# A change to a kernel

A Trainium2 kernel in Tile. Each change is traced through the code before it is run; then its result is given, and at the end why.

## The inputs

From the reference program:

~~~python
D_MODEL = 2048
BATCH = 1
SEQ = 256
DEPTH = 1
ATTN_WIDTH = D_MODEL // 2
HEAD_DIM = 64
N_DIFF_HEADS = ATTN_WIDTH // (2 * HEAD_DIM)
SSM_WIDTH = D_MODEL // 2
SSM_GROUP = 16
N_SSM_GROUPS = SSM_WIDTH // SSM_GROUP
SSM_STATE = 64
D_FF = -(-8 * D_MODEL // (3 * 256)) * 256
IN_COLS = 3 * ATTN_WIDTH + SSM_WIDTH + 2 * D_MODEL
Q_BLOCK = 128
EPS = 1e-6
DT_MIN = 1e-3
DT_MAX = 1e-1
NEG_INF = -1e30
kernel_name = "hybrid_diffattn_s5_gated_block"
_first_inputs = setup_inputs
_narrow_inputs = setup_inputs
~~~

The reference program's inputs, by name, type and shape:

~~~text
x: float32 [1, 256, 2048]
w_in: float32 [1, 2048, 8192]
lambda_q1: float32 [1, 64]
lambda_k1: float32 [1, 64]
lambda_q2: float32 [1, 64]
lambda_k2: float32 [1, 64]
subln_w: float32 [1, 128]
ssm_a_re: float32 [1, 64, 64]
ssm_a_im: float32 [1, 64, 64]
ssm_log_dt: float32 [1, 64]
ssm_b_re: float32 [1, 64, 64, 16]
ssm_b_im: float32 [1, 64, 64, 16]
ssm_c_re: float32 [1, 64, 16, 64]
ssm_c_im: float32 [1, 64, 16, 64]
ssm_d: float32 [1, 64, 16]
w_glu: float32 [1, 1024, 1024]
b_glu: float32 [1, 1024]
w_attn_branch: float32 [1, 1024, 2048]
w_ssm_branch: float32 [1, 1024, 2048]
w_out: float32 [1, 2048, 2048]
norm_mix_pre: float32 [1, 2048]
norm_mix_post: float32 [1, 2048]
w_ffn_gate: float32 [1, 2048, 5632]
w_ffn_up: float32 [1, 2048, 5632]
w_ffn_down: float32 [1, 5632, 2048]
norm_ffn_pre: float32 [1, 2048]
norm_ffn_post: float32 [1, 2048]
~~~

## The kernel

This version passes the check below. Parts that the changes do not touch are left out, as marked.

~~~python
import math
from contextlib import ExitStack
import concourse.bass as bass
import concourse.tile as tile
from concourse import mybir
from concourse.masks import make_identity
from concourse._compat import with_exitstack
F32 = mybir.dt.float32
F32R = mybir.dt.float32r
BF16 = mybir.dt.bfloat16
I32 = mybir.dt.int32
AF = mybir.ActivationFunctionType
ALU = mybir.AluOpType
AX = mybir.AxisListType
PSUM = bass.MemoryType.PSUM
P = 128
S = 256
DM = 2048
AW = 1024
DFF = 5632
NH = 8
NG = 8
EPS = 1e-6
LAM_INIT = 0.8 - 0.6 * math.exp(0.0)
BG, PL = 1.35, False
WARM = 26
WARM2 = 11
PIN = 1
DEBUG = {}
class InOrder:
    def __init__(self, tc, engine, pin):
        self.tc, self.engine, self.pin = tc, engine, pin
    def __getattr__(self, name):
        f = getattr(self.engine, name)
        def call(*a, **kw):
            ins = f(*a, **kw)
            return self.tc.keep_in_program_order(ins) if self.pin[0] else ins
        return call
class Block:
    def __init__(self, name, nk, load, lhs, evac, order=None, pre=None, post=None,
                 budget=0.0, pool_lo=False, alloc=None, mm=None, ensure=None):
        self.name, self.nk, self.load, self.lhs, self.evac = name, nk, load, lhs, evac
        self.order, self.pre, self.post, self.budget = order, pre, post, budget
        self.pool_lo, self.alloc, self.mm, self.ensure = pool_lo, alloc, mm, ensure
def bank_order(nk, head=1, tail=2):
    steps = []
    banks = [(t, c) for t in range(2) for c in range(2)]
    if head:
        steps.append([(k, t, c) for t, c in banks for k in range(head)])
    for k in range(head, nk - tail):
        steps.append([(k, t, c) for t, c in banks])
    if tail:
        steps.append([(k, t, c) for t, c in banks for k in range(nk - tail, nk)])
    return steps
def token_order(nk, head=0, tail=0):
    steps = []
    if head:
        for t in range(2):
            for k in range(head):
                steps.append([(k, t, c) for c in range(2)])
    else:
        steps.append([(0, t, c) for t in range(2) for c in range(2)])
        head = 1
    for k in range(head, nk - tail):
        steps.append([(k, t, c) for t in range(2) for c in range(2)])
    for t in range(2):
        if tail:
            for c in range(2):
                steps.append([(k, t, c) for k in range(nk - tail, nk)])
    return steps
@with_exitstack
def hybrid_block_kernel(
# ... lines 73 to 78 left out
):
    nc = tc.nc
    pin = [True]
    V, A, T = (InOrder(tc, e, pin) for e in (nc.vector, nc.scalar, nc.tensor))
    G = nc.gpsimd
    def dbg(name, ap):
        if name in DEBUG:
            d = DEBUG[name]
            nc.sync.dma_start(d, ap.bitcast(F32) if ap.dtype == F32R else ap)
    x, out = x[0], out[0]
    w_in, w_glu, w_wa, w_ws, w_out = w_in[0], w_glu[0], w_attn_branch[0], w_ssm_branch[0], w_out[0]
    w_g, w_u, w_d = w_ffn_gate[0], w_ffn_up[0], w_ffn_down[0]
    const = ctx.enter_context(tc.tile_pool(name="const", bufs=1))
    tpool = ctx.enter_context(tc.tile_pool(name="tpool", bufs=2))
    b8 = ctx.enter_context(tc.tile_pool(name="b8", bufs=6))
    acc_pool = ctx.enter_context(tc.tile_pool(name="acc", bufs=4, space=PSUM))
    side_pool = ctx.enter_context(tc.tile_pool(name="side", bufs=2, space=PSUM))
    ring = ctx.enter_context(tc.tile_pool(name="ring", bufs=1))
    gap = ctx.enter_context(tc.tile_pool(name="gap", bufs=1))
    phase = ctx.enter_context(ExitStack())
    mixp = phase.enter_context(tc.tile_pool(name="mixp", bufs=1))
    late = {}
    uid = [0]
    def nm(s):
        uid[0] += 1
        return f"{s}_{uid[0]}"
    def side():
        return side_pool.tile([P, 512], F32, tag="side", name=nm("side"))
    def side2():
        return side_pool.tile([P, 2, 512], F32, tag="side2", name=nm("side2"), bufs=1)
    cyc = dict(n=0, t=None)
    def side4():
        cyc["n"] += 1
        if cyc["n"] % 4 == 3:
            cyc["t"] = side2()
        return side() if cyc["n"] % 4 in (1, 2) else cyc["t"][:, 1 if cyc["n"] % 4 == 0 else 0, :]
    def big8(dtype=F32, shape=(P, 2048)):
        return b8.tile(list(shape), dtype, tag="b8", name=nm("b8"))
    def small(shape, tag, dtype=F32, bufs=1, pool=None):
        return (pool or mixp).tile(list(shape), dtype, tag=tag, name=nm(tag), bufs=bufs)
    class Scratch:
        def __init__(self, pieces):
            self.t = pieces
            self.at = [0] * len(pieces)
            self.tags = {}
        def tile(self, shape, dtype=F32, tag=None, name=None, bufs=1):
            n = 1
            for d in shape[1:]:
                n *= d
            key = (tag, n)
            if tag is None or key not in self.tags:
                i = next(i for i, a in enumerate(self.at) if a + n <= self.t[i].shape[1])
                self.tags[key] = (i, self.at[i])
                self.at[i] += n
            i, a = self.tags[key]
            v = self.t[i][:shape[0], a:a + n]
            if len(shape) == 3:
                v = v.rearrange("p (a b) -> p a b", a=shape[1])
            return v
    ga = gap.tile([P, 2, 2, 1024], F32, name="ga")
    flat = []
    state = dict(loaded=0, split=0)
    raws, his, los = {}, {}, {}
    def do_load(i):
        blk, k = flat[i]
        if late.get("ffn") and i % 8 in (4, 6):
            r = big8(shape=(P, 2, 1024))
            blk.load(k, r)
            raws[i], raws[i + 1] = r[:, 0, :], r[:, 1, :]
            return 2
        r = ring.tile([P, 1, 1024], F32, tag="raw", name=nm("raw"), bufs=4)
        blk.load(k, r)
        raws[i] = r[:, 0, :]
        return 1
    def do_split(i):
        blk, k = flat[i]
        if late and i % 5 >= 3:
            h = late["pool"].tile([P, 1024], F32R, tag="hi", name=nm("hi"), bufs=2)
            l = late["pool"].tile([P, 1024], F32R, tag="lo", name=nm("lo"), bufs=2)
        else:
            h = ring.tile([P, 1024], F32R, tag="hi", name=nm("hi"), bufs=3)
            l = ring.tile([P, 1024], F32R, tag="lo", name=nm("lo"), bufs=3)
        if i == 0:
            first_split(h, l, raws.pop(0))
            his[i], los[i] = h, l
            return
        if blk.ensure:
            blk.ensure(k)
        A.copy(h, raws[i])
        (G if blk.pool_lo and k % 4 == 3 else V).tensor_tensor(l, raws[i], h.bitcast(F32), op=ALU.subtract)
        his[i], los[i] = h, l
        del raws[i]
    def ensure(i):
        hi_i = min(i + (4 if late else 2 if i else 1), len(flat) - 1)
        while state["loaded"] <= min(hi_i + (8 if late.get("ffn") else 4), len(flat) - 1):
            state["loaded"] += do_load(state["loaded"])
        while state["split"] <= hi_i:
            do_split(state["split"])
            state["split"] += 1
    tasks = []
    def pump(budget):
        was, pin[0] = pin[0], False
        while budget > 0 and tasks:
            try:
                r = next(tasks[0][1])
                if r == "switch":
                    tasks.append(tasks.pop(0))
                else:
                    budget -= r
            except StopIteration:
                tasks.pop(0)
        pin[0] = was
        return budget
    carry = [0.0]
    def drain(name):
        while any(n == name for n, _ in tasks):
            try:
                if next(tasks[0][1]) == "switch":
                    tasks.append(tasks.pop(0))
            except StopIteration:
                tasks.pop(0)
    def run_block(blk, base):
        if blk.pre:
            blk.pre()
        accs = blk.alloc() if blk.alloc else {
            (t, c): acc_pool.tile([P, 512], F32, tag="acc", name=nm("acc"))
            for t in range(2) for c in range(2)}
        left = {}
        for st in blk.order:
            for k, t, c in st:
                left[(k, t, c)] = 1
        seen = {}
        total = {}
        for st in blk.order:
            for m in st:
                key = blk.akey(m) if hasattr(blk, "akey") else (m[1], m[2])
                total[key] = total.get(key, 0) + 1
        queued = []
        for st in blk.order:
            ensure(base + max(m[0] for m in st))
            for m in st:
                k, t, c = m
                key = blk.akey(m) if hasattr(blk, "akey") else (t, c)
                n = seen.get(key, 0)
                seen[key] = n + 1
                first, last = n == 0, n + 1 == total[key]
                h, l = his[base + k], los[base + k]
                if base == 0 and k < 3:
                    queued.append((accs[key], blk.lhs(k, t), h, l, slice(c * 512, c * 512 + 512), first, k))
                elif blk.mm:
                    blk.mm(m, accs, h, l, first, last)
                else:
                    xh, xl = blk.lhs(k, t)
                    ps = accs[key]
                    cs = slice(c * 512, c * 512 + 512)
                    T.matmul(ps, xh, h[:, cs], start=first, stop=False)
                    T.matmul(ps, xh, l[:, cs], start=False, stop=False)
                    T.matmul(ps, xl, h[:, cs], start=False, stop=last)
                if last:
                    blk.evac(key, accs)
            queued.sort(key=lambda q: (q[6], q[4].start))
            for n in range(3):
                for ps, x2, h, l, cs, first, _ in queued:
                    T.matmul(ps, x2[n // 2], (l if n == 1 else h)[:, cs], start=first and n == 0, stop=False)
            if base == 0 and st[0][0] == PIN:
                pin[0] = False
            queued.clear()
            carry[0] += blk.budget * len(st) / 4.0
            carry[0] = min(pump(carry[0]), blk.budget) if tasks else 0.0
        for k in range(blk.nk):
            his.pop(base + k, None)
            los.pop(base + k, None)
        if blk.post:
            blk.post()
    def load_std(w, col):
        def f(k, r):
            nc.sync.dma_start(
                r, w[k * P:(k + r.shape[1]) * P, col:col + 1024].rearrange("(a p) c -> p a c", p=P))
        return f
    ident = const.tile([P, P], F32, name="ident")
    make_identity(nc, ident)
    identb = const.tile([P, P], BF16, name="identb")
    maskb = const.tile([P, P], BF16, name="maskb")
    half = const.tile([P, 4], F32, name="half")
    G.memset(half, -0.5)
    def transpose(dst, src, rows=P):
        T.transpose(dst, src, ident[:rows, :rows])
    xT_h = tpool.tile([P, 16, S], F32R, tag="T16", name="xT_h")
    xT_l = tpool.tile([P, 16, S], F32R, tag="T16", name="xT_l")
    xn = [big8(), big8()]
    wrow = const.tile([16, P], F32, name="wrow")
    A.dma_start(wrow, norm_mix_pre[0].rearrange("(a p) -> a p", p=P))
    prow = const.tile([96, P], F32, name="prow")
    r0 = 0
    rows = []
    for ap, n in ((norm_ffn_pre[0].rearrange("(a p) -> a p", p=P), 16),
# ... lines 275 to 277 left out
                  (ssm_a_im[0].rearrange("(a g) p -> a (g p)", g=2), 32)):
        rows.append((ap, r0, n))
        r0 += n
    def load_x(cb):
        for t in range(2):
            nc.sync.dma_start(xn[t][:, cb * 512:cb * 512 + 512],
                              x[t * P:(t + 1) * P, cb * 512:cb * 512 + 512])
    def load_x0(cc):
        for t in range(2):
            nc.sync.dma_start(xn[t][:, cc:cc + 256], x[t * P:(t + 1) * P, cc:cc + 256])
    load_x0(0)
    warm = big8(BF16, (P, P))
    V.memset(warm, 0.0)
    def warm_up(n):
        for _ in range(n):
            T.matmul(wps[:, :P], warm, warm, start=True, stop=True)
    wps = side()
    warm_up(WARM)
    wmix = const.tile([P, 16], F32, name="wmix")
# ... lines 297 to 299 left out
    par = const.tile([P, 96], F32, name="par")
    wffn, bglu, dT, are, aim = (par[:, a:b] for a, b in ((0, 16), (16, 24), (24, 32), (32, 64), (64, 96)))
    ssx = const.tile([P, 2, 4], F32, name="ssx")
    def x_transposes(kk):
        ps = side4()
        for j in range(2):
            for t in range(2):
                k = 2 * kk + j
                transpose(ps[:, j * S + t * P:j * S + t * P + P], xn[t][:, k * P:(k + 1) * P])
        return ps
    def x_hi(k, ps):
        c = k % 2 * S
        A.activation(xT_h[:, k, :], ps[:, c:c + S], AF.Identity, scale=wmix[:, k:k + 1])
    def x_lo(k, ps):
        c = k % 2 * S
        V.scalar_tensor_tensor(xT_l[:, k, :], ps[:, c:c + S], wmix[:, k:k + 1],
                               xT_h[:, k, :].bitcast(F32), op0=ALU.mult, op1=ALU.subtract)
    def x_piece(kk):
        ps = x_transposes(kk)
        for k in (2 * kk, 2 * kk + 1):
            x_hi(k, ps)
            x_lo(k, ps)
    def make_rstd(ss, n, tag, inv):
        ms = const.tile([P, n], F32, name=nm(tag + "m"))
        V.tensor_scalar(ms, ss, inv, EPS, op0=ALU.mult, op1=ALU.add)
        r = const.tile([P, n], F32, name=nm(tag))
        G.tensor_tensor(r, ms, half[:, :n], op=ALU.pow)
        return r
    hold = {}
    def x_norm(i):
        if 0 <= i < 8:
            t, cb = i % 2, i // 2
            tc.keep_in_program_order(A.activation(
                small([P, 512], "prob", bufs=3), xn[t][:, cb * 512:cb * 512 + 512], AF.Square,
                accum_out=ssx[:, t, cb:cb + 1]))
        if i == 7:
            tot = const.tile([P, 2], F32, name="ssxt")
            V.tensor_reduce(tot, ssx, axis=AX.X, op=ALU.add)
            hold["rstd"] = make_rstd(tot, 2, "rstdx", 1.0 / DM)
    def dve_exp(dst, src, n, pool):
        M = 12582912.0 + 127.0
        t = {k: pool.tile([P, n], F32, tag=f"ex{k}", name=nm("ex")) for k in "xkrp"}
        V.tensor_scalar(t["x"], src, -87.0, 89.0, op0=ALU.max, op1=ALU.min)
        V.tensor_scalar(t["k"], t["x"], 1.4426950408889634, M, op0=ALU.mult, op1=ALU.add)
        V.tensor_scalar(t["p"], t["k"], M, None, op0=ALU.subtract)
# ... lines 345 to 351 left out
    def dve_sincos(s_out, c_out, th, n, pool):
        M = 12582912.0
        t = {k: pool.tile([P, n], F32, tag=f"sc{k}", name=nm("sc")) for k in "qnzsca"}
        q, nn, z, s, c, a = (t[k] for k in "qnzsca")
        V.tensor_scalar(q, th, 2.0 / math.pi, M, op0=ALU.mult, op1=ALU.add)
        V.tensor_scalar(nn, q, M, None, op0=ALU.subtract)
        hp = math.pi / 2
        import struct
        def trunc(v, bits):
            f = struct.unpack("<I", struct.pack("<f", v))[0]
            f &= ~((1 << (24 - bits)) - 1)
            return struct.unpack("<f", struct.pack("<I", f))[0]
# ... lines 364 to 369 left out
        V.tensor_tensor(z, a, a, op=ALU.mult)
# ... lines 371 to 375 left out
        V.scalar_tensor_tensor(s, s, 1.0, a, op0=ALU.add, op1=ALU.mult)
# ... lines 377 to 380 left out
        V.tensor_scalar(c, c, 1.0, None, op0=ALU.add)
        yield 0.35 * 6
        V.tensor_scalar(q.bitcast(I32), q.bitcast(I32), 3, None, op0=ALU.bitwise_and)
        V.tensor_copy(nn, q.bitcast(I32))
        V.tensor_scalar(a, nn, 2.0, None, op0=ALU.is_equal)
        V.scalar_tensor_tensor(a, nn, 0.0, a, op0=ALU.is_equal, op1=ALU.subtract)
        V.tensor_scalar(z, nn, 3.0, None, op0=ALU.is_equal)
        V.scalar_tensor_tensor(z, nn, 1.0, z, op0=ALU.is_equal, op1=ALU.subtract)
        yield 0.35 * 6
        V.tensor_tensor(q, s, z, op=ALU.mult)
        V.tensor_tensor(nn, c, a, op=ALU.mult)
        V.tensor_tensor(c_out, nn, q, op=ALU.subtract)
        V.tensor_tensor(q, s, a, op=ALU.mult)
        V.tensor_tensor(nn, c, z, op=ALU.mult)
        V.tensor_tensor(s_out, q, nn, op=ALU.add)
        yield 0.35 * 6
    def prep():
        V.tensor_copy(identb, ident)
        G.memset(maskb, 0.0)
        G.affine_select(out=maskb, in_=maskb, pattern=[[-1, P]], compare_op=ALU.is_ge,
                        fill=-1e30, base=0, channel_multiplier=1)
        fl = lambda t_: t_.rearrange("p a b -> p (a b)")
        pp = Scratch([ga.rearrange("p a b c -> p (a b c)"), fl(small([P, 4, S], "sre")), fl(small([P, 4, S], "sim"))])
        braw = [big8(shape=(32, 2048)) for _ in range(2)]
        for ap, r, n in rows:
            G.dma_start(prow[r:r + n, :], ap)
        for t_, ap in zip(braw, (ssm_b_re, ssm_b_im)):
            G.dma_start(t_, ap[0].rearrange("(a g) p h -> a (g p h)", g=2))
        cn = [mixp.tile([P, NG, 64], F32, name=nm("cn")) for _ in range(2)]
        for t_, ap in zip(cn, (ssm_c_re, ssm_c_im)):
            G.dma_start(t_, ap[0].rearrange("(a g) h p -> (g h) a p", g=8))
        ldt = pp.tile([32, 2], F32, name="ldt")
        G.dma_start(ldt, ssm_log_dt[0].rearrange("(a g) -> a g", g=2))
        lamv = pp.tile([P, 4, 64], F32, name="lamv")
        for j, ap in enumerate((lambda_q1, lambda_k1, lambda_q2, lambda_k2)):
            G.dma_start(lamv[:, j, :], ap.partition_broadcast(P) if False else ap.broadcast_to([P, 64]))
        subw = const.tile([P, P], F32, name="subw")
        G.dma_start(subw, subln_w.broadcast_to([P, P]))
# ... lines 419 to 422 left out
        ldx = pp.tile([32, 2, 64], F32, name="ldx")
# ... lines 424 to 426 left out
        e_in = pp.tile([P, 34], F32, name="e_in")
        V.tensor_copy(e_in[:, 0:32], ps[:, :32])
        lm = pp.tile([P, 2, 64], F32, name="lm")
        V.tensor_tensor(lm, lamv[:, 0:4:2, :], lamv[:, 1:4:2, :], op=ALU.mult)
        V.tensor_reduce(e_in[:, 32:34], lm, axis=AX.X, op=ALU.add)
        e1 = pp.tile([P, 34], F32, name="e1")
        dve_exp(e1, e_in, 34, pp)
        yield 2.0
        nlam = const.tile([P, 1], F32, name="nlam")
        V.tensor_tensor(nlam, e1[:, 33:34], e1[:, 32:33], op=ALU.subtract)
        V.tensor_scalar(nlam, nlam, LAM_INIT, None, op0=ALU.subtract)
# ... lines 438 to 441 left out
        adt = pp.tile([P, 32], F32, name="adt")
        V.tensor_tensor(adt, are, dt, op=ALU.mult)
        rr = mixp.tile([P, 32], F32, name="rr")
# ... lines 445 to 447 left out
        th = pp.tile([P, 8, 32], F32, name="th")
# ... lines 449 to 452 left out
        sn = pp.tile([P, 8, 32], F32, name="sn")
        cs = pp.tile([P, 8, 32], F32, name="cs")
        fl = lambda t_: t_.rearrange("p a b -> p (a b)")
        yield from dve_sincos(fl(sn), fl(cs), fl(th), 256, pp)
        w = [pp.tile([P, 32], F32, name=nm("cw")) for _ in range(6)]
# ... lines 458 to 460 left out
        V.tensor_tensor(w[2], are, are, op=ALU.mult)
        V.tensor_tensor(w[3], aim, aim, op=ALU.mult)
        V.tensor_tensor(w[2], w[2], w[3], op=ALU.add)
        V.reciprocal(w[2], w[2])
        V.tensor_tensor(w[3], w[0], are, op=ALU.mult)
        V.tensor_tensor(w[4], w[1], aim, op=ALU.mult)
        V.tensor_tensor(w[3], w[3], w[4], op=ALU.add)
        V.tensor_tensor(w[3], w[3], w[2], op=ALU.mult)
        V.tensor_tensor(w[4], w[1], are, op=ALU.mult)
        V.tensor_tensor(w[5], w[0], aim, op=ALU.mult)
        V.tensor_tensor(w[4], w[4], w[5], op=ALU.subtract)
        V.tensor_tensor(w[4], w[4], w[2], op=ALU.mult)
# ... lines 473 to 475 left out
        for t_ in braw:
            ps = side()
            for h in range(16):
                transpose(ps[:, h * 32:(h + 1) * 32],
                          t_.rearrange("a (q h) -> a h q", h=16)[:, h, :], 32)
            bps.append(ps.rearrange("p (h a) -> p h a", h=16))
            yield 0.5
        bb = [mixp.tile([P, 32, 16], F32, name=nm("bb")) for _ in range(2)]
        bc = lambda c_: c_.unsqueeze(1).broadcast_to([P, 16, 32])
        tmp = [pp.tile([P, 16, 32], F32, name=nm("bt")) for _ in range(2)]
        for o, (c0, c1, op) in enumerate(((cre, cim, ALU.subtract), (cim, cre, ALU.add))):
            V.tensor_tensor(tmp[0], bps[0], bc(c0), op=ALU.mult)
            V.tensor_tensor(tmp[1], bps[1], bc(c1), op=ALU.mult)
# ... lines 489 to 491 left out
        for base in (0, 4):
            c_ = mixp.tile([P, 32, 16], F32, name=nm("tabc"))
            s_ = mixp.tile([P, 32, 16], F32, name=nm("tabs"))
            G.memset(c_[:, :, 0:1], 1.0)
            G.memset(s_[:, :, 0:1], 0.0)
            t1 = pp.tile([P, 32, 8], F32, tag="tt1", name=nm("tt1"))
            t2 = pp.tile([P, 32, 8], F32, tag="tt2", name=nm("tt2"))
            for l in range(4):
                n = 1 << l
                pc = cs[:, base + l, :].unsqueeze(2).broadcast_to([P, 32, n])
                ps_ = sn[:, base + l, :].unsqueeze(2).broadcast_to([P, 32, n])
                G.tensor_tensor(t1[:, :, :n], c_[:, :, :n], pc, op=ALU.mult)
                G.tensor_tensor(t2[:, :, :n], s_[:, :, :n], ps_, op=ALU.mult)
# ... lines 505 to 507 left out
                G.tensor_tensor(s_[:, :, n:2 * n], t1[:, :, :n], t2[:, :, :n], op=ALU.add)
            tabs.append((c_, s_))
            yield 0.2
        dbg("bb_re", bb[0]); dbg("bb_im", bb[1]); dbg("rr", rr)
        hold.update(bb=bb, tabs=tabs, cn=cn)
        blkB, blkC = [], []
        for i in range(2):
            blkB.append([mixp.tile([P, 4, 32], F32, name=nm("blkB")) for _ in range(2)])
            blkC.append([mixp.tile([P, 4, 32], F32, name=nm("blkC")) for _ in range(2)])
            for t_ in blkB[i] + blkC[i]:
                G.memset(t_, 0.0)
        hold.update(blkB=blkB, blkC=blkC)
        yield 0.1
    def table(hh):
        (cb, sb), (ca, sa) = hold["tabs"]
        sl = slice(2 * hh, 2 * hh + 2)
        tcs = small([P, 2, 16, 16], "tabC", bufs=2)
# ... lines 525 to 528 left out
        G.tensor_tensor(tcs, hi(ca), lo(cb), op=ALU.mult)
        G.tensor_tensor(t2, hi(sa), lo(sb), op=ALU.mult)
        G.tensor_tensor(tcs, tcs, t2, op=ALU.subtract)
        G.tensor_tensor(tss, hi(sa), lo(cb), op=ALU.mult)
# ... lines 533 to 536 left out
    def ssm():
# ... lines 538 to 550 left out
        def finish(g, bC, sre, sim):
            yp = side()
            for o, st in enumerate((sre, sim)):
                for j in range(4):
                    T.matmul(yp[32 * j:32 * j + 32, :S], bC[o][:, j, :], st[:, j, :],
                             start=(o == 0), stop=(o == 1), skip_group_check=True)
            V.scalar_tensor_tensor(uT[:, g, :], uT[:, g, :], dT[:, g:g + 1], yp[:, :S],
                                   op0=ALU.mult, op1=ALU.add)
# ... lines 559 to 588 left out
        def bu_mm(hf):
            uh, ul, bh, bl, _ = hold["grp"]
            bu = side2()
            for o in range(2):
                for bx, ux, n in ((bh, uh, 0), (bl, uh, 1), (bh, ul, 2)):
                    for jj in range(2):
                        j = 2 * hf + jj
                        rsl = slice(32 * j, 32 * j + 32)
                        T.matmul(bu[:, jj, o * S:(o + 1) * S], bx[rsl, o, :], ux[rsl, :],
                                 start=(o == 0 and n == 0), stop=(n == 2), skip_group_check=True)
            return bu
# ... lines 600 to 658 left out
        for k in range(8):
            A.copy(y1h[:, k, :], uT[:, k, :])
            V.tensor_tensor(y1l[:, k, :], uT[:, k, :], y1h[:, k, :].bitcast(F32), op=ALU.subtract)
            yield 0.4
        dbg("yT", uT)
    def attn():
        q, k, v = hold["q"], hold["k"], hold["v"]
        yh = big8(F32R, (P, 8, S))
        yl = big8(F32R, (P, 8, S))
        hold["ya"] = (yh, yl)
        live = {}
        def s_qk(h):
            ps = side()
            for i, src in enumerate((q, k)):
                for t in range(2):
                    transpose(ps[:, i * S + t * P:i * S + t * P + P],
                              src[:, t * 1024 + h * P:t * 1024 + (h + 1) * P])
            qk = small([P, 2, S], "qk")
            A.copy(qk.rearrange("p a b -> p (a b)"), ps)
            live["qk", h] = qk
            yield 0.1
        off = (0, 256)
        def s_soft(h):
            qk = live.pop(("qk", h))
            ps = side2()
            sc = [ps[:, :, 0:P], ps[:, :, P:3 * P]]
            for t in range(2):
                n = (t + 1) * P
                for c in range(2):
                    cr = slice(64 * c, 64 * c + 64)
                    T.matmul(sc[t][:, c, :], qk[cr, 0, t * P:(t + 1) * P], qk[cr, 1, 0:n],
                             start=(t == 0), stop=False, skip_group_check=True)
            for t in range(2):
                for c in range(2):
                    T.matmul(sc[t][:, c, t * P:t * P + P], identb, maskb,
                             start=False, stop=(t == 1), skip_group_check=True)
            mx = small([P, 2, 2], "mx", bufs=2)
            for t in range(2):
                V.tensor_reduce(mx[:, t, :], sc[t], axis=AX.X, op=ALU.max)
            nmx = small([P, 2, 2], "nmx", bufs=2)
            V.tensor_scalar(nmx, mx, -0.125, None, op0=ALU.mult)
# ... lines 700 to 702 left out
            for t in range(2):
                n = (t + 1) * P
                for c in range(2):
                    A.activation(p_[:, off[t] + c * n:off[t] + (c + 1) * n], sc[t][:, c, :],
                                 AF.Exp, bias=nmx[:, t, c:c + 1], scale=0.125,
                                 accum_out=sm[:, t, c:c + 1])
            live["p", h] = p_
            live["sm", h] = sm
            yield 0.2
        def s_a(h):
            p_, sm = live["p", h], live.pop(("sm", h))
            rs = small([P, 2, 2], "rs", bufs=2)
            V.reciprocal(rs, sm)
            V.tensor_tensor(rs[:, :, 1], rs[:, :, 1], hold["nlam"].broadcast_to([P, 2]), op=ALU.mult)
            for t in range(2):
                n = (t + 1) * P
                p0, p1 = (p_[:, off[t] + c * n:off[t] + (c + 1) * n] for c in range(2))
                V.tensor_scalar(p1, p1, rs[:, t, 1:2], None, op0=ALU.mult)
                V.scalar_tensor_tensor(p0, p0, rs[:, t, 0:1], p1, op0=ALU.mult, op1=ALU.add)
            yield 0.9
        def s_at(h):
            p_ = live.pop(("p", h))
            ps = side()
            for i, (t, kt) in enumerate(((0, 0), (1, 0), (1, 1))):
                transpose(ps[:, i * P:(i + 1) * P], p_[:, off[t] + kt * P:off[t] + (kt + 1) * P])
            aT = small([P, 384], "aT", bufs=2)
            A.copy(aT, ps[:, :384])
            live["aT", h] = aT
            yield 0.1
        def s_pv(h):
            aT = live.pop(("aT", h))
            ps = side()
            vv = lambda kt: v[:, kt * 1024 + h * P:kt * 1024 + (h + 1) * P]
            T.matmul(ps[:, 0:P], aT[:, 0:P], vv(0), start=True, stop=False, skip_group_check=True)
            T.matmul(ps[:, P:2 * P], aT[:, P:2 * P], vv(0), start=False, stop=False, skip_group_check=True)
            T.matmul(ps[:, P:2 * P], aT[:, 2 * P:3 * P], vv(1), start=False, stop=True, skip_group_check=True)
            ss = small([P, 2], "oss", bufs=2)
            o = small([P, 2, P], "o", bufs=3)
            V.tensor_copy(o.rearrange("p a b -> p (a b)"), ps[:, :S])
            for t in range(2):
                A.activation(ps[:, t * P:(t + 1) * P], o[:, t, :], AF.Square, accum_out=ss[:, t:t + 1])
            ms = small([P, 2], "oms", bufs=2)
            V.tensor_scalar(ms, ss, 1.0 / P, EPS, op0=ALU.mult, op1=ALU.add)
# ... lines 746 to 749 left out
        def s_o(h):
            o, ro = live["o", h]
            for t in range(2):
                V.scalar_tensor_tensor(o[:, t, :], o[:, t, :], ro[:, t:t + 1], hold["subw"],
                                       op0=ALU.mult, op1=ALU.mult)
            yield 0.4
        def s_out(h):
            o, _ = live.pop(("o", h))
            ps = side()
            for t in range(2):
                transpose(ps[:, t * P:(t + 1) * P], o[:, t, :])
            A.copy(yh[:, h, :], ps[:, :S])
            V.tensor_tensor(yl[:, h, :], ps[:, :S], yh[:, h, :].bitcast(F32), op=ALU.subtract)
            yield 0.4
        stages = (s_qk, s_soft, s_a, s_at, s_pv, s_o, s_out)
        for w in range(NH + len(stages) - 1):
            for i in reversed(range(len(stages))):
                if 0 <= w - i < NH:
                    yield from stages[i](w - i)
    def lhs_of(th, tl):
        def f(k, t):
            return th[:, k, t * P:(t + 1) * P], tl[:, k, t * P:(t + 1) * P]
        return f
    eng = [0]
    def scaled_copy(dst, src, sc):
        eng[0] += 1
        if eng[0] % 4:
            A.activation(dst, src, AF.Copy, scale=sc)
        else:
            V.tensor_scalar(dst, src, sc, None, op0=ALU.mult)
    def proj_evac(name):
        def f(key, accs):
            t, c = key
            if name not in hold:
                hold[name] = big8()
            scaled_copy(hold[name][:, t * 1024 + c * 512:t * 1024 + c * 512 + 512], accs[key],
                        hold["rstd"][:, t:t + 1])
        return f
    lx = lhs_of(xT_h, xT_l)
    blocks = []
    def add(*a, **kw):
        b = Block(*a, **kw)
        if b.order is None:
            b.order = bank_order(b.nk)
        blocks.append(b)
        return b
    def first_split(h, l, raw):
        ps = x_transposes(0)
        warm_up(WARM2)
        lo, hi = slice(0, 512), slice(512, 1024)
        V.tensor_copy(h[:, lo], raw[:, lo])
        x_hi(0, ps)
        A.copy(h[:, hi], raw[:, hi])
        for cs in (lo, hi):
            V.tensor_tensor(l[:, cs], raw[:, cs], h[:, cs].bitcast(F32), op=ALU.subtract)
        x_lo(0, ps)
        x_hi(1, ps)
        x_lo(1, ps)
    xdone = [1]
    def x_ensure(k):
        while xdone[0] <= min(k // 2, 7):
            x_piece(xdone[0])
            xdone[0] += 1
        x_norm(k - 8)
    def first_load(k, r):
        if k == 0:
            for c in (0, 512):
                nc.sync.dma_start(r[:, 0, c:c + 512], w_in[0:P, 3072 + c:3584 + c])
            load_x0(256)
            return
        load_std(w_in, 3072)(k, r)
        if k in (1, 3, 6):
            load_x((1, 3, 6).index(k) + 1)
    tasks.append(("prep", prep()))
    add("ssm", 16, first_load, lx, proj_evac("u"), budget=1.2, ensure=x_ensure)
    def post_u():
        dbg("u", hold["u"])
        tasks.append(("s5", ssm()))
    blocks[-1].post = post_u
    add("q", 16, load_std(w_in, 0), lx, proj_evac("q"), budget=BG, pool_lo=PL)
    add("k", 16, load_std(w_in, 1024), lx, proj_evac("k"), budget=BG, pool_lo=PL)
    add("v", 16, load_std(w_in, 2048), lx, proj_evac("v"), budget=BG, pool_lo=PL)
    def post_v():
        tasks.append(("attn", attn()))
        hold["switch"] = True
    blocks[-1].post = post_v
    def ga_evac(half_):
        def f(key, accs):
            t, c = key
            scaled_copy(ga[:, t, half_, c * 512:c * 512 + 512], accs[key], hold["rstd"][:, t:t + 1])
        return f
    for hf in range(2):
        add(f"ga{hf}", 16, load_std(w_in, 4096 + 1024 * hf), lx, ga_evac(hf), budget=BG, pool_lo=PL)
    def wa_pre():
        drain("attn")
        for t in range(2):
            for hf in range(2):
                A.activation(ga[:, t, hf, :], ga[:, t, hf, :], AF.Sigmoid)
        dbg("ya_h", hold["ya"][0]); dbg("ya_l", hold["ya"][1])
    def lya(k, t):
        yh, yl = hold["ya"]
        return yh[:, k, t * P:(t + 1) * P], yl[:, k, t * P:(t + 1) * P]
    def wa_evac(hf):
        def f(key, accs):
            t, c = key
            d = ga[:, t, hf, c * 512:c * 512 + 512]
            V.tensor_tensor(d, accs[key], d, op=ALU.mult)
        return f
    for hf in range(2):
        add(f"wa{hf}", 8, load_std(w_wa, 1024 * hf), lya, wa_evac(hf), budget=BG, pool_lo=PL,
            pre=wa_pre if hf == 0 else None)
    def gs_evac(half_):
        def f(key, accs):
            t, c = key
            if ("gs", half_) not in hold:
                hold[("gs", half_)] = big8()
            A.activation(hold[("gs", half_)][:, t * 1024 + c * 512:t * 1024 + c * 512 + 512], accs[key],
                         AF.Sigmoid, scale=hold["rstd"][:, t:t + 1])
        return f
    for hf in range(2):
        add(f"gs{hf}", 16, load_std(w_in, 6144 + 1024 * hf), lx, gs_evac(hf), budget=BG, pool_lo=PL)
    def glu_pre():
        drain("s5")
        phase.close()
        late["pool"] = phase.enter_context(tc.tile_pool(name="late", bufs=1))
        hold["y2"] = (big8(F32R, (P, 8, S)), big8(F32R, (P, 8, S)))
    def glu_alloc():
        return [acc_pool.tile([P, 512], F32, tag="acc", name=nm("acc")) for _ in range(4)]
    def glu_mm(m, accs, h, l, first, last):
        k, mt, _ = m
        y1h, y1l = hold["y1"]
        ps = accs[mt // 2][:, (mt % 2) * S:(mt % 2) * S + S]
        ws = slice(mt * P, (mt + 1) * P)
        T.matmul(ps, h[:, ws], y1h[:, k, :], start=(first and mt % 2 == 0), stop=False, skip_group_check=True)
        T.matmul(ps, h[:, ws], y1l[:, k, :], start=False, stop=False, skip_group_check=True)
        T.matmul(ps, l[:, ws], y1h[:, k, :], start=False, stop=last, skip_group_check=True)
    def glu_evac(key, accs):
        mt = key[0]
        if mt % 2 == 0:
            return
        for m in (mt - 1, mt):
            ps = accs[m // 2][:, (m % 2) * S:(m % 2) * S + S]
            sg = small([P, S], "glus", bufs=2, pool=late["pool"])
            A.activation(sg, ps, AF.Sigmoid, bias=bglu[:, m:m + 1])
            V.tensor_tensor(sg, sg, hold["yT"][:, m, :], op=ALU.mult)
            y2h, y2l = hold["y2"]
            A.copy(y2h[:, m, :], sg)
            V.tensor_tensor(y2l[:, m, :], sg, y2h[:, m, :].bitcast(F32), op=ALU.subtract)
    add("glu", 8, load_std(w_glu, 0), None, glu_evac, mm=glu_mm, alloc=glu_alloc, pre=glu_pre,
        order=[[(k, mt, 0) for mt in range(8)] for k in range(6)]
        + [[(k, mt, 0) for mt in (2 * b, 2 * b + 1) for k in (6, 7)] for b in range(4)], budget=0.6)
    def ly2(k, t):
        yh, yl = hold["y2"]
        return yh[:, k, t * P:(t + 1) * P], yl[:, k, t * P:(t + 1) * P]
    def ws_evac(hf):
        def f(key, accs):
            t, c = key
            g = hold[("gs", hf)][:, t * 1024 + c * 512:t * 1024 + c * 512 + 512]
            d = ga[:, t, hf, c * 512:c * 512 + 512]
            V.tensor_tensor(g, accs[key], g, op=ALU.mult)
            V.tensor_tensor(d, d, g, op=ALU.add)
        return f
    mT = {}
    def m_transpose(hf):
        if not mT:
            mT["h"] = tpool.tile([P, 16, S], F32R, tag="T16", name="mT_h")
            mT["l"] = tpool.tile([P, 16, S], F32R, tag="T16", name="mT_l")
# ... lines 917 to 928 left out
    def ws_post(hf):
        def f():
            tasks.append((f"mt{hf}", m_transpose(hf)))
        return f
    for hf in range(2):
        add(f"ws{hf}", 8, load_std(w_ws, 1024 * hf), ly2, ws_evac(hf), budget=0.8, post=ws_post(hf))
    def lm(k, t):
        return mT["h"][:, k, t * P:(t + 1) * P], mT["l"][:, k, t * P:(t + 1) * P]
    ssm_ = const.tile([P, 2, 4], F32, name="ssm_")
    ssh = const.tile([P, 2, 4], F32, name="ssh")
    hx = []
    wpost = []
    def wo_pre():
        drain("mt0")
        drain("mt1")
        w_ = big8()
        A.dma_start(w_, norm_mix_post.broadcast_to([P, DM]))
        wpost.append(w_)
        for t in range(2):
            h_ = big8()
            A.dma_start(h_, x[t * P:(t + 1) * P, :])
            hx.append(h_)
        hold["mix"] = [big8(), big8()]
    def wo_evac(hf):
        def f(key, accs):
            t, c = key
            cc = hf * 1024 + c * 512
            junk = ga[:, 0, 0, 0:512]
            A.activation(junk, accs[key], AF.Square, accum_out=ssm_[:, t, 2 * hf + c:2 * hf + c + 1])
            V.tensor_tensor(hold["mix"][t][:, cc:cc + 512], accs[key], wpost[0][:, cc:cc + 512], op=ALU.mult)
            if hf == 1 and c == 1:
                norm_h(t)
                if t == 0:
                    h_piece(0, 0)
                    h_piece(0, 1)
                else:
                    for tt, cb in ((1, 0), (0, 2), (1, 1), (0, 3), (1, 2), (1, 3)):
                        h_piece(tt, cb)
        return f
    zT = {}
    rm = {}
    def norm_h(t):
        tot = const.tile([P, 1], F32, name=nm("mtot"))
        V.tensor_reduce(tot, ssm_[:, t, :], axis=AX.X, op=ALU.add)
        rm[t] = make_rstd(tot, 1, "rstdm", 1.0 / DM)
        if not zT:
            zT["h"] = tpool.tile([P, 16, S], F32R, tag="T16", name="zT_h")
            zT["l"] = tpool.tile([P, 16, S], F32R, tag="T16", name="zT_l")
    def h_piece(t, cb):
        cs = slice(cb * 512, cb * 512 + 512)
        V.scalar_tensor_tensor(hx[t][:, cs], hold["mix"][t][:, cs], rm[t], hx[t][:, cs],
                               op0=ALU.mult, op1=ALU.add)
        ps = side4()
        for j in range(4):
            k = 4 * cb + j
            transpose(ps[:, j * P:(j + 1) * P], hx[t][:, k * P:(k + 1) * P])
        for j in range(4):
            k = 4 * cb + j
            d = slice(t * P, (t + 1) * P)
            A.activation(zT["h"][:, k, d], ps[:, j * P:(j + 1) * P], AF.Identity, scale=wffn[:, k:k + 1])
            V.scalar_tensor_tensor(zT["l"][:, k, d], ps[:, j * P:(j + 1) * P], wffn[:, k:k + 1],
                                   zT["h"][:, k, d].bitcast(F32), op0=ALU.mult, op1=ALU.subtract)
    def wo_post():
        late["ffn"] = True
        hold["sc"] = big8()
        def norm2():
            junk = hold["sc"][:, 1536:2048]
            yield 4.0
            for t in range(2):
                for cb in range(4):
                    A.activation(junk, hx[t][:, cb * 512:cb * 512 + 512], AF.Square,
                                 accum_out=ssh[:, t, cb:cb + 1])
                    yield 0.5
            tot = const.tile([P, 2], F32, name="ssht")
            V.tensor_reduce(tot, ssh, axis=AX.X, op=ALU.add)
            hold["rstd2"] = make_rstd(tot, 2, "rstdh", 1.0 / DM)
            dbg("h0", hx[0]); dbg("h1", hx[1])
            yield 0.3
        tasks.append(("norm2", norm2()))
    add("wo0", 16, load_std(w_out, 0), lm, wo_evac(0), budget=0.6, pre=wo_pre)
    add("wo1", 16, load_std(w_out, 1024), lm, wo_evac(1), budget=0.6,
        order=token_order(16, tail=3), post=wo_post)
    def lz(k, t):
        return zT["h"][:, k, t * P:(t + 1) * P], zT["l"][:, k, t * P:(t + 1) * P]
    def load_ffn(b):
        def f(k, r):
            for w, c0 in ((w_g, 0), (w_u, 512)):
                nc.sync.dma_start(r[:, :, c0:c0 + 512],
                                  w[k * P:(k + r.shape[1]) * P, b * 512:(b + 1) * 512].rearrange("(a p) c -> p a c", p=P))
        return f
    hid = {}
    wpost2 = []
    def ffn_evac(b):
        def f(key, accs):
            t, c = key
            if c == 0:
                return
            if "hT" not in hold:
                hold["hT"] = late["pool"].tile([P, 44, S], F32, name="hT")
            sg = hold["sc"][:, t * 512:t * 512 + 512]
            A.activation(sg, accs[(t, 0)], AF.Silu, scale=hold["rstd2"][:, t:t + 1])
            V.scalar_tensor_tensor(sg, accs[(t, 1)], hold["rstd2"][:, t:t + 1], sg,
                                   op0=ALU.mult, op1=ALU.mult)
            hid[(b, t)] = sg
            if t == 1:
                tasks.append((f"hid{b}", hid_t(b)))
        return f
    def hid_t(b):
        for t in range(2):
            ps = side4()
            sg = hid.pop((b, t))
            for j in range(4):
                transpose(ps[:, j * P:(j + 1) * P], sg[:, j * P:(j + 1) * P])
            A.copy(hold["hT"][:, 4 * b:4 * b + 4, t * P:(t + 1) * P], ps.rearrange("p (j q) -> p j q", j=4))
            yield 0.5
    NB = DFF // 512
    for b in range(NB):
        pre = None
        if b == 1:
            def pre():
                w_ = big8()
                A.dma_start(w_, norm_ffn_post.broadcast_to([P, DM]))
                wpost2.append(w_)
        add(f"ffn{b}", 16, load_ffn(b), lz, ffn_evac(b), budget=0.6, pre=pre,
            )
    blocks[-NB].order = token_order(16, head=4)[:8] + bank_order(16)[4:]
    def norm2_first():
        drain("norm2")
    blocks[-NB].post = norm2_first
    hs = {}
    def down_ensure(ci):
        if ci % 2:
            return
        k = ci // 2
        hh = small([P, S], "hTh", F32R, bufs=3, pool=late["pool"])
        hl = small([P, S], "hTl", F32R, bufs=3, pool=late["pool"])
        A.copy(hh, hold["hT"][:, k, :])
        V.tensor_tensor(hl, hold["hT"][:, k, :], hh.bitcast(F32), op=ALU.subtract)
        hs[k] = (hh, hl)
    def ldn(ci, t):
        hh, hl = hs[ci // 2]
        return hh[:, t * P:(t + 1) * P], hl[:, t * P:(t + 1) * P]
    def load_dn(ci, r):
        k, c0, n = ci // 2, ci % 2 * 1024, r.shape[1]
        nc.sync.dma_start(r.rearrange("p a c -> p (a c)"), w_d[k * P:(k + 1) * P, c0:c0 + 1024 * n])
    def dn_alloc():
        d = {}
        wide = side2()
        for t in range(2):
            for c in range(4):
                if c < 2:
                    d[(t, c)] = acc_pool.tile([P, 512], F32, tag="acc", name=nm("acc"))
                else:
                    d[(t, c)] = side() if t == 1 else wide[:, c - 2, :]
        return d
    ssf = const.tile([P, 2, 4], F32, name="ssf")
    def dn_evac(key, accs):
        t, c = key
        if key == (0, 0):
            hold["f"] = [tpool.tile([P, DM], F32, tag="T16", name=nm("f")) for _ in range(2)]
            pin[0] = True
        if key == (0, 2):
            return
        cs = (2, 3) if key == (0, 3) else (c,)
        for c_ in cs:
            A.activation(hold["sc"][:, 1536:2048], accs[(t, c_)], AF.Square, accum_out=ssf[:, t, c_:c_ + 1])
        if c == 3:
            tot = const.tile([P, 1], F32, name=nm("ftot"))
            V.tensor_reduce(tot, ssf[:, t, :], axis=AX.X, op=ALU.add)
            hold["rf", t] = make_rstd(tot, 1, "rstdf", 1.0 / DM)
        for c_ in cs:
            sl = slice(c_ * 512, c_ * 512 + 512)
# ... lines 1101 to 1110 left out
    def dn_finish(t, c0, n, eng=None):
        f, r, cs = hold["f"][t], hold["rf", t], slice(c0, c0 + n)
        if eng:
            A.activation(f[:, cs], f[:, cs], AF.Copy, scale=r)
            eng.tensor_tensor(hx[t][:, cs], f[:, cs], hx[t][:, cs], op=ALU.add)
        else:
            V.scalar_tensor_tensor(hx[t][:, cs], f[:, cs], r, hx[t][:, cs], op0=ALU.mult, op1=ALU.add)
        nc.sync.dma_start(out[t * P:(t + 1) * P, cs], hx[t][:, cs])
    dn_order = []
    nck = 88
    for ci in range(nck - 4):
        dn_order.append([(ci, t, c) for t in range(2) for c in range(2)])
    for t in range(2):
        for hf in range(2):
            for c in range(2):
                dn_order.append([(nck - 4 + hf, t, c), (nck - 2 + hf, t, c)])
    def dn_pre():
        for b in range(NB):
            drain(f"hid{b}")
    bd = add("down", nck, load_dn, ldn, dn_evac, order=dn_order, alloc=dn_alloc, pre=dn_pre, ensure=down_ensure)
    bd.akey = lambda m: (m[1], m[2] + 2 * (m[0] % 2))
    for b in blocks:
        b.base = len(flat)
        for k in range(b.nk):
            flat.append((b, k))
    for b in blocks:
        run_block(b, b.base)
_INS = ['x', 'w_in', 'lambda_q1', 'lambda_k1', 'lambda_q2', 'lambda_k2', 'subln_w',
        'ssm_a_re', 'ssm_a_im', 'ssm_log_dt', 'ssm_b_re', 'ssm_b_im', 'ssm_c_re', 'ssm_c_im', 'ssm_d',
        'w_glu', 'b_glu', 'w_attn_branch', 'w_ssm_branch', 'w_out', 'norm_mix_pre', 'norm_mix_post',
        'w_ffn_gate', 'w_ffn_up', 'w_ffn_down', 'norm_ffn_pre', 'norm_ffn_post']
_OUTS = [((1, 256, 2048), 'float32')]
def kernel(**inputs):
# ... lines 1144 to 1147 left out
    from concourse.bass_utils import run_bass_kernel_spmd as _run
    nc = _bacc.Bacc("TRN2", target_bir_lowering=False, num_devices=1)
    arrays, args = {}, []
    for name in _INS:
        a = _np.ascontiguousarray(inputs[name])
        arrays[f"in_{name}_dram"] = a
        args.append(nc.dram_tensor(f"in_{name}_dram", a.shape, _mybir.dt.from_np(a.dtype), kind="ExternalInput").ap())
    for i, (shape, dtype) in enumerate(_OUTS):
        dt = _mybir.dt.from_np(_np.dtype(dtype))
        args.append(nc.dram_tensor(f"out_{i}_dram", shape, dt, kind="ExternalOutput").ap())
    with _tile.TileContext(nc, schedule_with_timeline_sim=True) as tc:
        hybrid_block_kernel(tc, *args)
    r = _run(nc, [arrays], core_ids=[0])
    got = tuple(r.results[0][f"out_{i}_dram"] for i in range(len(_OUTS)))
    return got[0]
~~~

## The check

Each version is built for the chip and then run in the instruction-level simulator with its race detector on. The run must end, and the outputs must be finite and agree with the reference within bounds. A version can fail by a data race, a semaphore race, a deadlock, NaN or inf, wrong values, a read of memory that it has not written, or a refusal by the build. The simulator fills memory that was never written with NaN and refuses most reads of bytes that still belong to an earlier tile. Tile gives a tile its slot at its first write; tiles of one tag take their slots in the order in which the code first writes them, while other ready work may be reordered; a deadlock over slots is found when the kernel is built.

## Change 1, to the kernel above

~~~diff
--- before.py
+++ after.py
@@ -38,10 +38,11 @@
         return call
 class Block:
     def __init__(self, name, nk, load, lhs, evac, order=None, pre=None, post=None,
-                 budget=0.0, pool_lo=False, alloc=None, mm=None, ensure=None):
+                 budget=0.0, pool_lo=False, alloc=None, mm=None, ensure=None, before=None):
         self.name, self.nk, self.load, self.lhs, self.evac = name, nk, load, lhs, evac
         self.order, self.pre, self.post, self.budget = order, pre, post, budget
         self.pool_lo, self.alloc, self.mm, self.ensure = pool_lo, alloc, mm, ensure
+        self.before = before or {}
 def bank_order(nk, head=1, tail=2):
     steps = []
     banks = [(t, c) for t in range(2) for c in range(2)]
@@ -137,7 +138,7 @@
             return v
     ga = gap.tile([P, 2, 2, 1024], F32, name="ga")
     flat = []
-    state = dict(loaded=0, split=0)
+    state = dict(loaded=0, split=0, cap=None)
     raws, his, los = {}, {}, {}
     def do_load(i):
         blk, k = flat[i]
@@ -169,8 +170,9 @@
         his[i], los[i] = h, l
         del raws[i]
     def ensure(i):
-        hi_i = min(i + (4 if late else 2 if i else 1), len(flat) - 1)
-        while state["loaded"] <= min(hi_i + (8 if late.get("ffn") else 4), len(flat) - 1):
+        ahead = min(i + (4 if late else 2 if i else 1), len(flat) - 1)
+        hi_i = ahead if state["cap"] is None else min(ahead, state["cap"])
+        while state["loaded"] <= min(ahead + (8 if late.get("ffn") else 4), len(flat) - 1):
             state["loaded"] += do_load(state["loaded"])
         while state["split"] <= hi_i:
             do_split(state["split"])
@@ -214,7 +216,9 @@
                 key = blk.akey(m) if hasattr(blk, "akey") else (m[1], m[2])
                 total[key] = total.get(key, 0) + 1
         queued = []
-        for st in blk.order:
+        for n_st, st in enumerate(blk.order):
+            if n_st in blk.before:
+                blk.before[n_st]()
             ensure(base + max(m[0] for m in st))
             for m in st:
                 k, t, c = m
@@ -955,15 +959,11 @@
             cc = hf * 1024 + c * 512
             junk = ga[:, 0, 0, 0:512]
             A.activation(junk, accs[key], AF.Square, accum_out=ssm_[:, t, 2 * hf + c:2 * hf + c + 1])
+            if hf == 1 and c == 1:
+                norm_h(t)
             V.tensor_tensor(hold["mix"][t][:, cc:cc + 512], accs[key], wpost[0][:, cc:cc + 512], op=ALU.mult)
             if hf == 1 and c == 1:
-                norm_h(t)
-                if t == 0:
-                    h_piece(0, 0)
-                    h_piece(0, 1)
-                else:
-                    for tt, cb in ((1, 0), (0, 2), (1, 1), (0, 3), (1, 2), (1, 3)):
-                        h_piece(tt, cb)
+                h_add(t, 0)
         return f
     zT = {}
     rm = {}
@@ -974,10 +974,11 @@
         if not zT:
             zT["h"] = tpool.tile([P, 16, S], F32R, tag="T16", name="zT_h")
             zT["l"] = tpool.tile([P, 16, S], F32R, tag="T16", name="zT_l")
-    def h_piece(t, cb):
+    def h_add(t, cb):
         cs = slice(cb * 512, cb * 512 + 512)
         V.scalar_tensor_tensor(hx[t][:, cs], hold["mix"][t][:, cs], rm[t], hx[t][:, cs],
                                op0=ALU.mult, op1=ALU.add)
+    def h_transpose(t, cb):
         ps = side4()
         for j in range(4):
             k = 4 * cb + j
@@ -991,23 +992,25 @@
     def wo_post():
         late["ffn"] = True
         hold["sc"] = big8()
-        def norm2():
-            junk = hold["sc"][:, 1536:2048]
-            yield 4.0
-            for t in range(2):
-                for cb in range(4):
-                    A.activation(junk, hx[t][:, cb * 512:cb * 512 + 512], AF.Square,
-                                 accum_out=ssh[:, t, cb:cb + 1])
-                    yield 0.5
-            tot = const.tile([P, 2], F32, name="ssht")
-            V.tensor_reduce(tot, ssh, axis=AX.X, op=ALU.add)
-            hold["rstd2"] = make_rstd(tot, 2, "rstdh", 1.0 / DM)
-            dbg("h0", hx[0]); dbg("h1", hx[1])
-            yield 0.3
-        tasks.append(("norm2", norm2()))
+    def h_square(t, cb):
+        A.activation(hold["sc"][:, 1536:2048], hx[t][:, cb * 512:cb * 512 + 512], AF.Square,
+                     accum_out=ssh[:, t, cb:cb + 1])
+    def norm2():
+        tot = const.tile([P, 2], F32, name="ssht")
+        V.tensor_reduce(tot, ssh, axis=AX.X, op=ALU.add)
+        hold["rstd2"] = make_rstd(tot, 2, "rstdh", 1.0 / DM)
+        pin[0] = False
     add("wo0", 16, load_std(w_out, 0), lm, wo_evac(0), budget=0.6, pre=wo_pre)
     add("wo1", 16, load_std(w_out, 1024), lm, wo_evac(1), budget=0.6,
-        order=token_order(16, tail=3), post=wo_post)
+        order=token_order(16, tail=3)[:-2] + [[(13, 1, 0), (13, 1, 1)], [(14, 1, 0), (15, 1, 0)],
+                                              [(14, 1, 1), (15, 1, 1)]],
+        before={12: lambda: cap(1, True), 13: lambda: cap(1, True), 16: lambda: cap(2), 17: lambda: h_transpose(0, 0)},
+        post=wo_post)
+    wo1 = blocks[-1]
+    def cap(n, start=False):
+        state["cap"] = None if n is None else wo1.base + 16 + n
+        if start:
+            pin[0] = True
     def lz(k, t):
         return zT["h"][:, k, t * P:(t + 1) * P], zT["l"][:, k, t * P:(t + 1) * P]
     def load_ffn(b):
@@ -1052,9 +1055,20 @@
         add(f"ffn{b}", 16, load_ffn(b), lz, ffn_evac(b), budget=0.6, pre=pre,
             )
     blocks[-NB].order = token_order(16, head=4)[:8] + bank_order(16)[4:]
-    def norm2_first():
-        drain("norm2")
-    blocks[-NB].post = norm2_first
+    def steps(*fs):
+        def f():
+            for g, *a in fs:
+                g(*a)
+        return f
+    blocks[-NB].before = {
+        0: steps((cap, 3)), 2: steps((h_transpose, 1, 0)),
+        4: steps((cap, None), (h_add, 0, 1), (h_transpose, 0, 1)),
+        6: steps((h_add, 1, 1), (h_transpose, 1, 1), (h_square, 0, 0), (h_square, 1, 0)),
+        8: steps((h_add, 0, 2), (h_transpose, 0, 2), (h_square, 0, 1)),
+        10: steps((h_add, 1, 2), (h_transpose, 1, 2), (h_square, 1, 1)),
+        12: steps((h_add, 0, 3), (h_transpose, 0, 3), (h_square, 0, 2)),
+        14: steps((h_add, 1, 3), (h_transpose, 1, 3), (h_square, 1, 2)),
+        16: steps((h_square, 0, 3), (h_square, 1, 3), (norm2,))}
     hs = {}
     def down_ensure(ci):
         if ci % 2:
~~~

### Trace

1. The diff, in order.
   - `Block.__init__` gains `before`, a dict from step index to a callable. `run_block` calls it ahead of that step's `ensure`.
   - `ensure` clips the splits at `state["cap"]`. Loads still follow the unclipped `ahead`. Tags touched: `raw` (4), `hi`/`lo` (3 ring + 2 late), `b8` (6).
   - `wo_evac(1)` calls `norm_h(t)` before the `mix` product, then only `h_add(t, 0)`.
   - `h_piece` becomes `h_add` (VectorE, `hx` and `mix`) and `h_transpose` (`side4` PSUM, `zT`).
   - The `norm2` generator becomes `h_square` (ScalarE, writes `hold["sc"]`, accumulates into `ssh`) and a plain `norm2`, which ends with `pin[0] = False`.
   - `wo1` gets a new tail order, caps, and `pin[0] = True`.
   - ffn0 gets a `before` table and loses its `post`.

2. The wo1 order. `token_order(16, tail=3)` gives step 0 for k=0, steps 1 to 12 for k=1 to 12, and four tail steps 13 to 16. `[:-2]` keeps 0 to 14. The added steps are 15: k=13, t=1, both c; 16: k=14,15 for (1,0); 17: k=14,15 for (1,1). Each key still gets 16 products, so `first` and `last` are right. (0,1) ends at step 14, (1,0) at 16, (1,1) at 17. `norm_h(t)` runs after the ScalarE square of column 3 has been written, and columns 0 to 2 came earlier, so the moved call reads four written columns of `ssm_`.

3. The ffn0 order. `token_order(16, head=4)[:8]` gives steps 0 to 3 (t=0, k=0..3) and 4 to 7 (t=1). `bank_order(16)[4:]` gives k=4..13 at steps 8 to 17 and the tail k=14,15 at step 18. Is each `zT` chunk written before its first read?
   - t=0 chunk 0: wo1 step 17, read at ffn0 step 0.
   - t=1 chunk 0: step 2, read at step 4.
   - Chunk 1: steps 4 and 6, read at step 8.
   - Chunk 2: steps 8 and 10, read at 12.
   - Chunk 3: steps 12 and 14, read at 16.

   Every write comes first. `rstd2` is set at step 16 and read by `ffn_evac` at step 18.

4. Names. `cap` is defined after the lambdas that call it, but they run only in `run_block`, when `wo1.base` is set. `steps` and `h_square` exist before use. These close.

5. Pinning. `cap(1, True)` sets `pin[0]` true before wo1 step 12. `pump` saves and restores it, and the `PIN` line acts only at `base == 0`. So every `V`, `A` and `T` instruction outside `pump` is kept in program order until `norm2` at ffn0 step 16. From here a slot wait by a pinned instruction must be met by work emitted earlier, or by work not queued behind it.

6. The `hi`/`lo` slots under pinning. Split i reuses the slot of split i-5. Let F be ffn0's base.
   - wo1 step 12 splits F (slot of k=11, finished at step 11). Step 13 is capped at F+1 (slot of k=12, done).
   - Step 16, cap 2: F+2 takes k=13's slot, last used at step 15.
   - ffn0 step 0, cap 3: F+3 takes k=14's slot, last used at wo1 step 17.
   - Step 4: F+4 takes k=15's. Step 5: F+5 takes F+0's, last used at step 4.
   - Step 12 (k=8): F+12 takes F+7's slot, done at step 11.
   - Step 18: F+19 needs F+14's slot, which is used in that same step, but `pin` is false by then.

   The caps were placed precisely for this tag, and it holds.

7. The `b8` tag, `bufs=6`. Does the longer life of `mix` fit? `wo_pre` makes `wpost`, two `hx` and two `mix`. Before the change the last `h_piece` freed `mix` at the end of wo1. Now `h_add(0, 3)` at ffn0 step 12 and `h_add(1, 3)` at step 14 still read it. `wpost` ends at wo1 step 17. So early in ffn0, `hx` and `mix` hold four slots and two remain.

8. Loads into those two. `wo_post` sets `late["ffn"]`, so `do_load` uses `big8` when `i % 8 in (4, 6)`. F = 96 + 16 + 32 + 8 + 16 + 32 = 200, and 200 % 8 = 0. After wo1's last `ensure`, `ahead` is F+3 and loads have reached F+7, so `loaded` is F+8.
   - ffn0 step 0: `ahead` = F+4, loads run through F+12. Items 8 to 11 use `raw`; F+12 takes a `big8` tile (X1, items 12 and 13). `loaded` = F+14.
   - Step 1: the limit is F+13, nothing.
   - Step 2: the limit is F+14, so F+14 takes another `big8` tile (X2, items 14 and 15). `loaded` = F+16.
   - Steps 3 to 7: the limit is at most F+15, nothing.

   All six slots are claimed: `hx` ×2, `mix` ×2, X1, X2.

9. The next `b8` tile. `hold["sc"] = big8()` is called in `wo_post`, but a tile gets its slot at its first write. That write is `A.activation(hold["sc"][:, 1536:2048], ...)` in `h_square(0, 0)`, at ffn0 step 6. Tiles of one tag are first written in code order, so `sc` comes seventh, after X1 and X2.

10. Who can free a slot for `sc`?
    - X1 is freed after the splits of F+12 and F+13, emitted at steps 12 and 13. Each begins with a pinned `A.copy(h, raws[i])`, behind `h_square(0, 0)` on ScalarE.
    - X2 is freed later, by the splits of F+14 and F+15.
    - `mix[0]` is freed by `h_add(0, 3)` at step 12 on VectorE. Pinned VectorE work before it includes the subtract of split F+6 (step 6, after the squares), which reads `h` written by an `A.copy` behind `h_square`.
    - `mix[1]` is freed later still. `hx` lives to the end.

    Every release therefore sits behind the instruction that waits for it.

11. Could something slip past? The squares are issued through `A`, outside `pump`, with `pin[0]` true, so later ScalarE copies may not overtake them. If X1's load instead stayed behind load F+11 on its queue, that load waits in tag `raw` for split F+7, emitted at step 7, also behind the square, while `sc` must still follow X1. The cycle closes either way. In the old version the squares ran unpinned and `mix` was already released.

12. Remaining places. `raw` can have loads waiting on splits emitted later, but those loads are unpinned DMAs. `h_transpose` reads rows that `h_add` has just written. The bodies of `m_transpose` and part of `dn_evac` are left out, and neither bears on this cycle.

13. Weighing. Values, read order and the `hi`/`lo` slots hold. The `b8` count does not: at ffn0 step 6 a pinned ScalarE write needs a seventh slot, and only work queued behind it can free one. This holds on every schedule that respects the pinned order, so the forecast is a deadlock over slots, found at the build.

Verdict before the run: it deadlocks (chance of passing: 5 in 100).

### Result

The version deadlocked.

~~~text
DeadlockException: Deadlock detected!
Tile raw_1132_6011 (needed by I-6012, InstDMACopy from kernel.py::1019) is waiting for a slot of tag 'raw' of pool 'ring' (bufs=4); all of that tag's slots are held by raw_1112_5913, raw_1113_5916, raw_1130_6005, raw_1131_6008.
Tile b8_1125_6000 (needed by I-6111, InstActivation from kernel.py::36) is waiting for a slot of tag 'b8' of pool 'b8' (bufs=6); all of that tag's slots are held by b8_1012_5361, b8_1013_5363, b8_1014_5365, b8_1015_5366, b8_1134_6017, b8_1138_6049.
If the tiles on a line above must be live at the same time, raise bufs= for their tag or give some of them another tag.
  line 1172, in kernel: with _tile.TileContext(nc, schedule_with_timeline_sim=True) as tc:
~~~

## Trying a fix

Steps 9 and 10 found it: `b8_1125` is `sc`; `b8_1012` to `b8_1015` are `hx` and `mix`; `b8_1134` and `b8_1138` are X1 and X2. `raw_1132` is F+10's load, awaiting split F+6. Moving `h_square(0, 0)` ahead of step 0's `ensure` makes `sc` precede X1.

~~~diff
--- before.py
+++ after.py
@@ -1062,7 +1062,7 @@
         return f
     blocks[-NB].before = {
-        0: steps((cap, 3)), 2: steps((h_transpose, 1, 0)),
+        0: steps((cap, 3), (h_square, 0, 0)), 2: steps((h_transpose, 1, 0)),
         4: steps((cap, None), (h_add, 0, 1), (h_transpose, 0, 1)),
-        6: steps((h_add, 1, 1), (h_transpose, 1, 1), (h_square, 0, 0), (h_square, 1, 0)),
+        6: steps((h_add, 1, 1), (h_transpose, 1, 1), (h_square, 1, 0)),
         8: steps((h_add, 0, 2), (h_transpose, 0, 2), (h_square, 0, 1)),
         10: steps((h_add, 1, 2), (h_transpose, 1, 2), (h_square, 1, 1)),
~~~

`h_add(0, 0)` has already written the rows squared, and `hx` and `mix` leave two `b8` slots once `wpost` ends. `sc` and X1 take them. X2 now waits, but `h_add(0, 3)` at step 12 frees `mix[0]` without needing X2, whose first split comes at step 14. The later loads have three slots beside `hx` and `sc`. The main risk is a second deadlock hidden in a left-out part. Chance of passing: 86 in 100.

The patched version passed the check.

The run confirms that giving `sc` its slot before X1 and X2 breaks the cycle, and it shows no second fault; the patched version was not run on a chip. The patch cures the fault for the check and keeps the change's order apart from one square. X2's load must now wait for a release, such as that of `mix[0]`. The three slots that the try counts for the later loads hold only within ffn0: the `pre` of ffn1 loads `wpost2` into one more `b8` tile, and its use must be in the left-out lines. The same square placed in `wo_post` after `hold["sc"]` would also come early enough.

## Why change 1 failed

The deciding rule comes from the stated check and the code: tiles of one tag take their slots at their first writes, in code order, so a pinned first write needs a slot whose release does not itself wait for that write, through program order, data or another slot. Before the change two things protected these lines: the squares ran unpinned inside `pump`, and `mix` was finished by the end of wo1. The patched version supplies such a slot, because `wpost` and the earlier tiles are done.

On a chip. The build stops while the instructions are being ordered, so no program exists and nothing reaches a chip.

The trace in hindsight. Steps 7 to 10 decided it, and they hold; step 9 fixed when `sc` needs its slot. The result settles step 11's alternative: both wide tiles held slots while an earlier `raw` load waited, so its branch about queue order was not needed. Step 12 touched the `raw` wait only in general terms, though it is the message's first `Tile` line; it follows from the same pinned square. The patched version passed with the left-out lines as they were.

To carry over. When a change pins instructions in program order or lengthens a tile's life, count its tag's live tiles at each first write, prefetched loads included. If no slot is free there, check that some release can happen without that write, because nothing it waits for, through program order, data or another slot, is held behind the write.
